# A change to a kernel

A Trainium2 kernel in raw Bass. Each change is traced through the code before it is run; then its result is given, and at the end why.

## The inputs

From the reference program:

~~~python
D_MODEL = 1024
BATCH = 1
SEQ = 1024
DEPTH = 2
CHUNK = 64
N_META = 16
S5_WIDTH = D_MODEL // 2
S5_GROUP = 16
S5_GROUPS = S5_WIDTH // S5_GROUP
S5_STATE = 64
S5_DT_MIN = 1e-3
S5_DT_MAX = 1e-1
DA_HEADS = 4
DA_HEAD_DIM = 64
DA_WIDTH = DA_HEADS * 2 * DA_HEAD_DIM
Q_BLOCK = 128
D_RNN = 1280
LRU_BLOCKS = 10
LRU_BLOCK_W = D_RNN // LRU_BLOCKS
CONV_WIDTH = 4
LRU_C = 8.0
N_GROUPS = 4
EXPERTS_PER_GROUP = 8
N_EXPERTS = N_GROUPS * EXPERTS_PER_GROUP
TOP_K_FINE = 2
D_EXPERT = 512
EXPERT_BLOCK = 128
ALPHA = (2 * DEPTH) ** 0.25
BETA = (8 * DEPTH) ** -0.25
LN_EPS = 1e-5
NEG_INF = -1e30
kernel_name = "hybrid_s5_diffattn_rglru_hmoe_block"
F32 = jnp.float32
~~~

The reference program's inputs, by name, type and shape:

~~~text
x: float32 [1, 1024, 1024]
meta: float32 [16, 1024]
l0_ln1_g: float32 [1024]
l0_ln1_b: float32 [1024]
l0_w_in: float32 [1024, 2048]
l0_s5_lambda_re: float32 [32, 64]
l0_s5_lambda_im: float32 [32, 64]
l0_s5_log_dt: float32 [32]
l0_s5_b_re: float32 [32, 64, 16]
l0_s5_b_im: float32 [32, 64, 16]
l0_s5_c_re: float32 [32, 16, 64]
l0_s5_c_im: float32 [32, 16, 64]
l0_s5_d: float32 [512]
l0_s5_w_glu: float32 [512, 512]
l0_s5_b_glu: float32 [512]
l0_da_lq1: float32 [64]
l0_da_lk1: float32 [64]
l0_da_lq2: float32 [64]
l0_da_lk2: float32 [64]
l0_da_subln_g: float32 [128]
l0_w_out: float32 [1024, 1024]
l0_ln2_g: float32 [1024]
l0_ln2_b: float32 [1024]
l0_moe_w_coarse: float32 [1024, 4]
l0_moe_b_coarse: float32 [4]
l0_moe_w_fine: float32 [4, 1024, 8]
l0_moe_b_fine: float32 [4, 8]
l0_moe_w_gate: float32 [32, 1024, 512]
l0_moe_w_up: float32 [32, 1024, 512]
l0_moe_w_down: float32 [32, 512, 1024]
l1_ln1_g: float32 [1024]
l1_ln1_b: float32 [1024]
l1_w_in: float32 [1024, 2560]
l1_conv_w: float32 [4, 1280]
l1_conv_b: float32 [1280]
l1_lru_w_a: float32 [10, 128, 128]
l1_lru_b_a: float32 [1280]
l1_lru_w_x: float32 [10, 128, 128]
l1_lru_b_x: float32 [1280]
l1_lru_lambda: float32 [1280]
l1_w_out: float32 [1280, 1024]
l1_ln2_g: float32 [1024]
l1_ln2_b: float32 [1024]
l1_moe_w_coarse: float32 [1024, 4]
l1_moe_b_coarse: float32 [4]
l1_moe_w_fine: float32 [4, 1024, 8]
l1_moe_b_fine: float32 [4, 8]
l1_moe_w_gate: float32 [32, 1024, 512]
l1_moe_w_up: float32 [32, 1024, 512]
l1_moe_w_down: float32 [32, 512, 1024]
~~~

## The kernel

This version passes the check below. Parts that the changes do not touch are left out, as marked.

~~~python
from contextlib import ExitStack
import numpy as np
import concourse.bass as bass
from concourse import mybir
P = 128
F32 = mybir.dt.float32
I32 = mybir.dt.int32
U32 = mybir.dt.uint32
ALU = mybir.AluOpType
ACT = mybir.ActivationFunctionType
AX_X = mybir.AxisListType.X
ds = bass.ds
D = 1024
KD = D // P
N_META = 16
SEQ = 1024
T = N_META + SEQ
TILES = [(0, N_META)] + [(N_META + P * i, P) for i in range(SEQ // P)]
NT = len(TILES)
DEPTH = 2
ALPHA = (2 * DEPTH) ** 0.25
LN_EPS = 1e-5
# ... lines 23 to 25 left out
HEADS = 4
HEAD_DIM = 64
LAM_INIT = 0.2
NEG = -1e30
LEAP = 4
STEPS = T // LEAP
# ... lines 32 to 35 left out
NE = GROUPS * PER_GROUP
# ... lines 37 to 43 left out
class Place:
    def __init__(self, nc, start):
        self.nc, self.at = nc, start
    def __call__(self, name, shape, dt=F32):
        self.at = (self.at + 31) // 32 * 32
        t = self.nc.alloc_sbuf_tensor_at(name, [P] + shape, dt, offset=self.at)
        self.at += int(np.prod(shape)) * 4
        assert self.at <= self.nc.sbuf_usable_end, (name, self.at)
        return t
class Order:
    def __init__(self, eng, sem):
        self.eng, self.sem, self.base, self.k = eng, sem, 0, 0
    def __call__(self, ins, wait=True):
# ... lines 57 to 68 left out
def bc(ap, n):
    return ap.unsqueeze(2).to_broadcast([ap.shape[0], ap.shape[1], n])
# ... lines 71 to 74 left out
        def _(pool):
            pool.memset(K.ident[:], 0.0).then_inc(made, 1)
            pool.wait_ge(made, 1)
            pool.affine_select(out=K.ident[:], in_=K.ident[:], compare_op=ALU.not_equal, fill=1.0, base=0,
                               pattern=[[-1, P]], channel_multiplier=1).then_inc(made, 1)
            pool.wait_ge(made, 2)
def s5_and_projections(nc, K, A):
    yT, qT, kT, v_rows = K.yT, K.qT, K.kT, K.v_rows
# ... lines 83 to 93 left out
    at = Place(nc, K.free_loop)
    u = at("s5_u", [S5_PAIRS, STEPS])
    loop_at = at.at
    X = [[at(f"s5_x{b}{c}", [4, 2, WIN + 1]) for c in range(2)] for b in range(2)]
# ... lines 98 to 112 left out
    S = lambda n: small[n][:]
# ... lines 114 to 118 left out
    sem = lambda n: K.sem("s5_" + n)
# ... lines 120 to 125 left out
     h_ready, y_ready, y_copied, glu_ready, sig_done, out_done, tokens_ready, dve_order, pool_order) = map(sem, (
        "a_ready", "a_copied", "w_re_ready", "w_im_ready", "w_turned", "w_copied", "dd_ready", "lag_ready", "lag_copied",
        "bu_ready", "bu_used", "g_ready", "h_ready", "y_ready", "y_copied", "glu_ready", "sig_done", "out_done", "tokens_ready", "dve_order",
        "pool_order"))
# ... lines 130 to 150 left out
    by_token = lambda t: t.rearrange("p (c j) -> p j c", j=LEAP)
    with ExitStack() as ctx:
        psum = lambda n: ctx.enter_context(nc.psum_tensor(n, [P, 512], F32))
        pa, py = [psum(f"s5_pa{i}") for i in range(2)], [psum(f"s5_py{i}") for i in range(2)]
        pb_all = ctx.enter_context(nc.psum_tensor("s5_pb", [P, 4, 512], F32))
        pb = [pb_all[:, i, :] for i in range(4)]
        block = ctx.enter_context(nc.Block())
        @block.sync
        def _(sp):
            for i in range(NT):
                src = meta if i == 0 else x[P * (i - 1):P * i, :]
                sp.dma_start(rows_of(i), src).then_inc(x_loaded[i], 16)
            sp.dma_start(ring[1][:], w_in[:, :, 512:1024]).then_inc(w_loaded[1], 16)
            sp.wait_ge(a_ready, N_U)
            sp.dma_start(ring[0][:], w_in[:, :, 1024:1536]).then_inc(w_loaded[2], 16)
            sp.wait_ge(a_ready, N_U + N_QK // 2)
            sp.dma_start(ring[1][:], w_in[:, :, 1536:2048]).then_inc(w_loaded[3], 16)
            sp.wait_ge(a_ready, N_U + N_QK)
            sp.dma_start(w_glu[:, 0:4, :], A["l0_s5_w_glu"].rearrange("(k p) c -> p k c", p=P)).then_inc(w_loaded[4], 16)
# ... lines 170 to 283 left out
        def _(act):
# ... lines 285 to 297 left out
            def turn(i):
                t0, m = TILES[i]
                act.wait_ge(x_turned, i + 1)
                for h in range(2):
                    act.copy(hT[:, 4 * h:4 * h + 4, :, t0 // LEAP:(t0 + m) // LEAP],
                             pb[2 * (i % 2) + h].rearrange("p (k t) -> p k t", k=4)[:, :, 0:m].rearrange("p k (c j) -> p k j c", j=LEAP)).then_inc(hT_copied, 1)
# ... lines 304 to 318 left out
            for c in range(2):
                for two in range(2):
                    rows = slice(64 * two, 64 * two + 64)
                    src = py[c][rows, :].rearrange("p (s two h) -> p s two h", two=2, h=16)[:, :, two, :]
                    act.mul(CA[rows, :, 0, c, 16 * two:16 * two + 16], src, (1.0, -1.0)[c]).then_inc(c_ready, 1)
            for s in range(S5_PAIRS):
                act.wait_ge(a_ready, s + 1)
                act.copy(u[:, s, :], pa[s % 2][:, 0:STEPS]).then_inc(a_copied, 1)
            for q in range(4):
                for c in range(2):
                    act.wait_ge(w_turned, 2 * q + c + 1)
                    act.copy(w_lhs[:, 4 * q:4 * q + 4, c, :], py[c][:].rearrange("p (s m) -> p s m", s=4)).then_inc(w_copied, 1)
            def bu(st):
                pass
            def lags(_):
                act.wait_ge(m_cleared, 1)
                for q in range(4):
                    act.wait_ge(lag_ready, q + 1)
                    lag = py[q % 2][:].rearrange("p (s d h) -> p s d h", s=4, d=LEAP)
                    for r in range(LEAP):
                        rows = slice(32 * r, 32 * r + 32)
                        act.copy(Mt[rows, 4 * q:4 * q + 4, LEAP - 1 - r:LEAP, :], lag[rows, :, 0:r + 1, :]).then_inc(lag_copied, 1)
            def chunk(n):
                f, j = n // LEAP, n % LEAP
                act.wait_ge(a_ready, N_U + n + 1)
                if f >= HEADS:
# ... lines 345 to 351 stand in the diff
                    act.activation(by_token(yT[:, t, :])[:, jo, :], py[jo % 2][:, 0:STEPS], ACT.Gelu_apprx_tanh).then_inc(y_copied, 1)
            def v(i):
                m = TILES[i][1]
                n = N_U + N_QK + i
                if i == 0:
                    act.wait_ge(h_ready, S5_STEPS)
                act.wait_ge(a_ready, n + 1)
                act.copy(v_rows[0:m, i, :], pa[n % 2][0:m, :]).then_inc(a_copied, 1)
            def glu(j):
# ... lines 361 to 363 left out
                for f in range(4):
                    act.wait_ge(glu_ready, 4 * j + f + 1)
                    act.activation(gate[:, f, o:o + c], pb[f][:, 0:c], ACT.Sigmoid, bias=b_glu[:, f:f + 1]).then_inc(sig_done, 1)
            for name, i in schedule():
                {"bu": bu, "lags": lags, "chunk": chunk, "y": y, "v": v, "glu": glu}[name](i)
            act.wait_ge(a_copied, N_U + N_QK + NT)
        @block.vector
        def _(dve):
            do = Order(dve, dve_order)
# ... lines 373 to 432 left out
            for two in range(2):
                rows = slice(64 * two, 64 * two + 64)
# ... lines 435 to 437 left out
            def square(cur, nxt):
                do(tt(msq[:, 0, :], cur[:, 0, :], cur[:, 0, :], ALU.mult), wait=False)
                do(tt(msq[:, 1, :], cur[:, 1, :], cur[:, 1, :], ALU.mult), wait=False)
                do(tt(msq[:, 2, :], cur[:, 0, :], cur[:, 1, :], ALU.mult))
                do(tt(nxt[:, 0, :], msq[:, 0, :], msq[:, 1, :], ALU.subtract), wait=False)
                do(tt(nxt[:, 1, :], msq[:, 2, :], msq[:, 2, :], ALU.add))
# ... lines 444 to 516 left out
        def _(pool):
# ... lines 518 to 531 left out
            for two in range(2):
                rows = slice(64 * two, 64 * two + 64)
                tt(w_state[rows, 1, :, :, 16 * two:16 * two + 16], by_state(g1)[rows], by_state(g2)[rows], ALU.add).then_inc(w_im_ready, 1)
# ... lines 535 to 537 left out
            for half in range(2):
                k0 = 1 + 2 * half
                power = lambda c: Ap[:, k0:k0 + 2, c, :].rearrange("p k s -> p s k").unsqueeze(3).to_broadcast([P, S5_PAIRS, 2, 32])
                out_of = lambda c: CA[:, :, 0, c, :].unsqueeze(2).to_broadcast([P, S5_PAIRS, 2, 32])
                for c, op in ((0, ALU.add), (1, ALU.subtract)):
                    do(tt(by_power(g1), out_of(c), power(0), ALU.mult), wait=False)
                    do(tt(by_power(g2), out_of(1 - c), power(1), ALU.mult))
                    do(tt(CA[:, :, k0:k0 + 2, c, :], by_power(g1), by_power(g2), op))
            pool.sem_inc(ca_ready, 1)
            for st in range(S5_STEPS):
                b, p0 = (st // 2) % 2, 2 * (st % 2)
                G = [X[b][c][:, p0:p0 + 2, :, 0:WIN] for c in range(2)]
                cj, sj = (t[:, 2 * st:2 * st + 2, 0:WIN].unsqueeze(2).to_broadcast([P, 2, 2, WIN]) for t in (cs, sn))
                pool.wait_ge(g_ready, st + 1)
                do(tt(tg[0][:], G[1], sj, ALU.mult), wait=False)
                do(tt(tg[1][:], G[0], sj, ALU.mult))
                do(tt(G[0], G[0], cj, ALU.mult), wait=False)
                do(tt(G[1], G[1], cj, ALU.mult))
                do(tt(G[0], G[0], tg[0][:], ALU.subtract), wait=False)
# ... lines 557 to 596 stand in the diff
            with nc.allow_non_contiguous_dma(reason="small parameters"):
                for i, n in enumerate(("lq1", "lk1", "lq2", "lk2")):
                    sp.dma_start(lq[i][:], A["l0_da_" + n].rearrange("(a d) -> a d", a=1).to_broadcast([P, HEAD_DIM])).then_inc(loaded, 16)
                sp.dma_start(g[:], A["l0_da_subln_g"].rearrange("(p a) -> p a", a=1)).then_inc(loaded, 16)
            load_w_out(sp, K, 0)
        @block.gpsimd
        def _(pool):
            pool.memset(hide[:], 0.0).then_inc(hide_made, 1)
# ... lines 605 to 823 stand in the diff
class Norm:
    def __init__(self, nc, K, name, at):
        self.K, self.nc = K, nc
        self.st, self.mv, self.ve, self.sd = (at(f"{name}_{n}", [w]) for n, w in (
            ("stats", 12), ("mean_var", 2), ("var_eps", 1), ("dev", 1)))
        self.rs, self.nm = at(name + "_rec_dev", [2]), at(name + "_neg_mean", [2])
        self.gain, self.bias = at(name + "_gain", [D]), at(name + "_bias", [D])
        self.var_ready, self.dev_ready, self.scales_ready, self.xn_ready, self.gained, self.h_ready, self.params = (
            K.sem(f"{name}_{n}") for n in ("var_ready", "dev_ready", "scales_ready", "xn_ready", "gained", "h_ready", "params"))
    def load(self, sp, gain, bias):
        for t, src in ((self.gain, gain), (self.bias, bias)):
            sp.dma_start(t[:], src.rearrange("(a d) -> a d", a=1).to_broadcast([P, D])).then_inc(self.params, 16)
    def statistics(self, dve, do, i):
        m = TILES[i][1]
# ... lines 838 to 841 left out
        dve.tensor_scalar(self.ve[0:m, :], self.mv[0:m, 1:2], LN_EPS, None, ALU.add).then_inc(self.var_ready, 1)
    def scales(self, dve, do, i):
        m, b = TILES[i][1], i % 2
# ... lines 845 to 847 left out
        do(dve.reciprocal(self.rs[0:m, b:b + 1], self.sd[0:m, :]))
        dve.tensor_scalar(self.nm[0:m, b:b + 1], self.mv[0:m, 0:1], self.rs[0:m, b:b + 1], -1.0, ALU.mult, ALU.mult).then_inc(self.scales_ready, 1)
# ... lines 850 to 856 left out
        act.activation(z, z, ACT.Identity, scale=self.rs[0:m, b:b + 1], bias=self.nm[0:m, b:b + 1]).then_inc(self.xn_ready, 1)
# ... lines 858 to 875 left out
def load_w_out(sp, K, layer):
    w, loaded = K.w_out[layer], K.w_out_loaded[layer]
# ... lines 878 to 880 left out
def project_and_norm(nc, K, A, layer, slices, at, residual):
    L = f"l{layer}"
# ... lines 883 to 886 left out
    sem = lambda n: K.sem(f"{L}_out_{n}")
    w_out, w_loaded = K.w_out[layer], K.w_out_loaded[layer]
    r_loaded, res_loaded = sem("r_loaded"), [sem("res_loaded0"), sem("res_loaded1")]
    o_ready, z_done, order, turned, hT_ready, lg_ready, lg_done, stored = map(sem, (
        "o_ready", "z_done", "order", "turned", "hT_ready", "lg_ready", "lg_done", "stored"))
    with ExitStack() as ctx:
        po = [[ctx.enter_context(nc.psum_tensor(f"{L}_po{b}{h}", [P, 512], F32)) for h in range(2)] for b in range(2)]
        pt = [ctx.enter_context(nc.psum_tensor(f"{L}_pt{h}", [P, 4, P], F32)) for h in range(2)]
        pl = ctx.enter_context(nc.psum_tensor(f"{L}_pl", [P, 36], F32))
        block = ctx.enter_context(nc.Block())
# ... lines 897 to 916 left out
        def _(pe):
# ... lines 918 to 923 left out
            def turn(i):
                m = TILES[i][1]
                pe.wait_ge(norm.h_ready, i + 1)
                for k in range(KD):
                    last = pe.transpose(pt[k // 4][:, k % 4, 0:m], K.H[0:m, i, P * k:P * k + P], K.ident[0:m, 0:m])
                last.then_inc(turned, 1)
# ... lines 930 to 951 left out
        def _(act):
            for i in range(NT + 1):
                if i >= 1:
                    m = TILES[i - 1][1]
                    act.wait_ge(turned, i)
                    for h in range(2):
                        act.copy(hT[:, 4 * h:4 * h + 4, 0:m], pt[h][:, :, 0:m]).then_inc(hT_ready, 1)
                if i < NT:
                    norm.act(act, i)
# ... lines 961 to 985 left out
        def _(pool):
            for i in range(NT - 1):
                norm.add_bias(pool, i)
HALF = 64
# ... lines 990 to 993 left out
NOVER = 30
NCOL = MAIN + NOVER
MAX_HALVES = T // HALF
NO_ROW = 1.0e6
UNITS, EARLY_UNITS = 8, 6
# ... lines 999 to 1007 left out
        self.big, self.rank, self.column, self.x, self.at = big, rank, column, x, at
# ... lines 1009 to 1018 left out
    seen, last = [], {}
# ... lines 1020 to 1025 left out
        last[it.e] = n
    return items, seen, last
def expert_buffers(nc, K, layer):
    L = f"l{layer}"
    at = Place(nc, K.base)
    E = K.E = Kept(nc)
# ... lines 1032 to 1035 left out
    E.loaded = [nc.alloc_semaphore(f"{L}_unit_loaded{i}") for i in range(UNITS)]
# ... lines 1037 to 1049 left out
def route(nc, K, layer):
    L = f"l{layer}"
    expert_buffers(nc, K, layer)
    at = Place(nc, K.E.free - (UNITS - EARLY_UNITS) * KD * F * 4)
    n = lambda name, shape, dt=F32: at(f"{L}_rt_{name}", shape, dt)
    iota, slots, rev, thr, tok = n("iota", [P]), n("slots", [P]), n("rev", [8]), n("thr", [MAX_HALVES]), n("tok", [NT])
    tri, ones, valid, lower = n("tri", [P]), n("ones", [P]), n("valid", [NT]), n("lower", [1])
    cm, vm, dif, G, v4 = n("cm", [NT]), n("vm", [NT]), n("dif", [NT, 4]), n("G", [NT, 4]), n("v4", [NT, 4])
    pg, f48, sel, v8 = n("pg", [NT]), n("f48", [NT, 4, 8]), n("sel", [NT, 8]), n("v8", [NT, 8])
    top = [n("top1", [NT]), n("top2", [NT])]
# ... lines 1060 to 1066 left out
    sq = n("sq", [NE, NE])
    places = n("places", [2, NT, NE])
    qf, add = n("qf", [NT, NE]), n("add", [NT, NE])
# ... lines 1070 to 1073 left out
    ov = n("ov", [NOVER])
    ind, ind2 = (t[:].rearrange("p i j -> p (i j)")[:, 0:NOVER * NE].rearrange("p (i j) -> p i j", j=NE) for t in (Pm, sq))
    sem = lambda x: K.sem(f"{L}_rt_{x}")
    made, order, exp_in, exp_done, m_ready, cum_ready, r_ready, r_used, tab_ready, ranked = map(sem, (
# ... lines 1078 to 1080 left out
    with nc.psum_tensor(L + "_p_cum", [P, 2, 512], F32) as pc, nc.psum_tensor(L + "_p_tab", [P, 3, NCOL], F32) as ptab, nc.Block() as block:
        @block.sync
        def _(sp):
            sp.wait_ge(ranked, 1)
            for u in range(EARLY_UNITS):
                if u % 3 == 0:
                    e = rank_register(sp, K, u // 3)
                load_unit(sp, K.E, u, e, K.E.loaded[u])
        @block.gpsimd
        def _(pool):
            kw = dict(allow_small_or_imprecise_dtypes=True)
# ... lines 1092 to 1105 left out
        def _(act):
            act.wait_ge(exp_in, 1)
            act.activation(dif[:], dif[:], ACT.Exp).then_inc(exp_done, 1)
            act.wait_ge(exp_in, 2)
            act.activation(e2[:], e2[:], ACT.Exp).then_inc(exp_done, 1)
# ... lines 1111 to 1123 left out
        def _(dve):
# ... lines 1125 to 1197 left out
            by_token = lambda v: v[:].unsqueeze(1).to_broadcast([P, NT, NE])
# ... lines 1199 to 1225 left out
            for h in range(2):
                rows = slice(HALF * h, HALF * h + HALF)
# ... lines 1228 to 1244 left out
def main_experts(nc, K, layer):
    L = f"l{layer}"
    E = K.E
    at = Place(nc, E.free)
    n = lambda name, shape, dt=F32: at(f"{L}_ex_{name}", shape, dt)
    K.ex = ex = {}
# ... lines 1251 to 1263 left out
    sem = lambda x: K.sem(f"{L}_main_{x}")
    pair = lambda x: [sem(x + "0"), sem(x + "1")]
    gathered, scattered = map(pair, ("gathered", "scattered"))
    x_turned, xT_a, xT_v, g_ready, u_ready, silu_done, hid_done, h_turned, hT_ready, ya_ready, yv_ready, y_a, y_v, paced = map(sem, (
        "x_turned", "xT_a", "xT_v", "g_ready", "u_ready", "silu_done", "hid_done", "h_turned", "hT_ready", "ya_ready", "yv_ready",
        "y_a", "y_v", "paced"))
    with ExitStack() as ctx:
        psum = lambda x, s: ctx.enter_context(nc.psum_tensor(f"{L}_main_{x}", s, F32))
        pg, pu, ph = psum("pg", [P, 512]), psum("pu", [P, 512]), psum("ph", [P, 4, P])
        px, py = [psum(f"px{i}", [P, 4, P]) for i in range(2)], [psum(f"py{i}", [P, 512]) for i in range(2)]
        block = ctx.enter_context(nc.Block())
# ... lines 1275 to 1442 left out
def over_experts(nc, K, layer):
    L = f"l{layer}"
# ... lines 1445 to 1448 left out
    sem = lambda x: K.sem(f"{L}_over_{x}")
    pair = lambda x: [sem(x + "0"), sem(x + "1")]
    loaded = [pair(x) for x in ("g_loaded", "u_loaded", "d_loaded")]
    gathered, scattered = map(pair, ("gathered", "scattered"))
    x_turned, xT_a, xT_v, g_ready, u_ready, silu_done, hid_done, h_turned, hT_ready, y_ready, y_a, idx_done, paced, over_done = map(sem, (
        "x_turned", "xT_a", "xT_v", "g_ready", "u_ready", "silu_done", "hid_done", "h_turned", "hT_ready", "y_ready",
        "y_a", "idx_done", "paced", "over_done"))
    with ExitStack() as ctx:
        psum = lambda x, s: ctx.enter_context(nc.psum_tensor(f"{L}_over_{x}", s, F32))
        pg, pu, ph, py = psum("pg", [P, 256]), psum("pu", [P, 256]), psum("ph", [P, 2, P]), psum("py", [P, 512])
        px = [psum(f"px{i}", [P, 4, P]) for i in range(2)]
        block = ctx.enter_context(nc.Block())
# ... lines 1461 to 1477 left out
        def _(sp):
            def step(i, j, par):
                e = sp.value_load(K.over[0:1, ds(j, 1)], min_val=0, max_val=NE - 1)
                if not (isinstance(j, int) and j < 2):
                    sp.wait_ge(y_ready, j - 1)
                for kind in range(3):
                    load_unit(sp, E, 3 * par + kind, e, loaded[kind][par])
            each(sp, step)
# ... lines 1486 to 1534 left out
        def _(act):
            def step(i, j, par):
                act.wait_ge(x_turned, j + 1)
                act.copy(xT[par][:, 0:4, 0:HALF], px[0][:, :, 0:HALF]).then_inc(xT_a, 1)
                act.wait_ge(g_ready, j + 1)
                act.activation(sil[:, 0:256], pg[:], ACT.Silu).then_inc(silu_done, 1)
                act.wait_ge(y_ready, j + 1)
                act.wait_ge(idx_done, 3 * j + 3)
                act.mul(yb[par][:, 0:512], py[:], gc[par][:, 0:1]).then_inc(y_a, 1)
            each(act, step)
        @block.vector
        def _(dve):
            def step(i, j, par):
                dve.wait_ge(x_turned, j + 1)
                dve.tensor_copy(xT[par][:, 4:8, 0:HALF], px[1][:, :, 0:HALF]).then_inc(xT_v, 1)
                dve.wait_ge(u_ready, j + 1)
                dve.wait_ge(silu_done, j + 1)
                dve.tensor_tensor(hid[par][:, 0:256], sil[:, 0:256], pu[:], ALU.mult).then_inc(hid_done, 1)
                dve.wait_ge(h_turned, j + 1)
                dve.tensor_copy(hT[:, 0:2, :], ph[:]).then_inc(hT_ready, 1)
            each(dve, step)
def combine_and_norm(nc, K, A, layer):
    L, lastl = f"l{layer}", layer == DEPTH - 1
    at = Place(nc, K.base)
    K.hT = None if lastl else at("h2T", [KD, T])
# ... lines 1560 to 1562 left out
    sem = lambda n: K.sem(f"{L}_cb_{n}")
    y_loaded = [sem(f"y_loaded{i}") for i in range(YB)]
    y_summed, z_done, order, turned, hT_ready, stored = map(sem, ("y_summed", "z_done", "order", "turned", "hT_ready", "stored"))
    with ExitStack() as ctx:
        pt = [[ctx.enter_context(nc.psum_tensor(f"{L}_cpt{b}{h}", [P, 4, P], F32)) for h in range(2)] for b in range(2)]
        block = ctx.enter_context(nc.Block())
        @block.sync
        def _(sp):
            norm.load(sp, A[L + "_ln2_g"], A[L + "_ln2_b"])
            for i in range(1 if lastl else 0, NT):
                t0, m = TILES[i]
                sp.wait_ge(norm.h_ready, i + 1)
                out = K.out[t0 - N_META:t0 - N_META + m, :] if lastl else K.h2_dram[t0:t0 + m, :]
                sp.dma_start(out, K.H[0:m, i, :]).then_inc(stored, 16)
            sp.wait_ge(stored, 16 * (NT - 1 if lastl else NT))
# ... lines 1578 to 1606 left out
        def _(pe):
            if not lastl:
                for i in range(NT):
                    m = TILES[i][1]
                    pe.wait_ge(norm.h_ready, i + 1)
                    if i >= 2:
                        pe.wait_ge(hT_ready, 2 * (i - 1))
                    for k in range(KD):
                        last = pe.transpose(pt[i % 2][k // 4][:, k % 4, 0:m], K.H[0:m, i, P * k:P * k + P], K.ident[0:m, 0:m])
                    last.then_inc(turned, 1)
# ... lines 1617 to 1637 left out
    at = Place(nc, K.free_hT)
    K.y1T = at("y1T", [NB, T])
    K.free_y1T = at.at
# ... lines 1641 to 1650 left out
    sem = lambda n: K.sem("lru_" + n)
    loaded, w_loaded = sem("loaded"), [sem("w_loaded0"), sem("w_loaded1")]
# ... lines 1653 to 1661 left out
        pa = [ctx.enter_context(nc.psum_tensor(f"lru_pa{i}", [P, 512], F32)) for i in range(2)]
        block = ctx.enter_context(nc.Block())
# ... lines 1664 to 1704 left out
        def _(pe):
            with pe.Fori(0, NB // 2) as i:
                for par in range(2):
                    products(pe, i, 2 * i + par, par)
# ... lines 1709 to 1727 left out
        def _(act):
            for counted in (rec_copied, gelu_done, sig_done):
                act.sem_inc(counted, 1)
            act.wait_ge(z_in, 1)
            act.activation(m1[:], m1[:], ACT.Exp, scale=-1.0).then_inc(z_exp, 1)
            with act.Fori(0, NB // 2) as i:
                for par in range(2):
                    acts(act, 2 * i + par, par)
# ... lines 1736 to 1800 left out
    def sem(self, name):
        self.sems.append(self.nc.alloc_semaphore(name))
        return self.sems[-1]
# ... lines 1804 to 1807 left out
def hybrid_block_kernel(nc, A, out):
    K = Kept(nc)
    K.A = A
    K.out = out.rearrange("a b d -> (a b) d")
    scratch = lambda n, rows: nc.dram_tensor(n, [rows, D], F32, kind="Internal").ap()
    K.h1_dram, K.h2_dram, K.y_dram = scratch("h1_rows", T), scratch("h2_rows", T), scratch("expert_rows", 2 * T)
    at = Place(nc, nc.sbuf_base)
    K.ident, K.logits = at("ident", [P]), at("logits", [NT, 36])
    K.tok_idx, K.half_row, K.gates = at("tok_idx", [NCOL], U32), at("half_row", [NCOL], U32), at("gates", [NCOL])
    K.x_idx, K.big_row, K.big_gate = at("x_idx", [N_X], U32), at("big_row", [N_BIG], U32), at("big_gate", [N_BIG])
    K.rank_expert, K.over = at("rank_expert", [NE], I32), at("over", [NOVER + 1], I32)
    K.base = at.at
    H_BYTES = NT * D * 4
    K.h_at = (nc.sbuf_usable_end - H_BYTES) // 32 * 32
    K.H = nc.alloc_sbuf_tensor_at("H", [P, NT, D], F32, offset=K.h_at)
    W_BYTES = [KD * D * 4, NB * D * 4]
    K.w_out0_at, K.w_out1_at = ((K.h_at - w) // 32 * 32 for w in W_BYTES)
    K.w_out = [Place(nc, K.w_out0_at)("w_out0", [KD, D]), Place(nc, K.w_out1_at)("w_out1", [NB, D])]
    K.w_out_loaded = [nc.alloc_semaphore(f"w_out{i}_loaded") for i in range(2)]
    at = Place(nc, K.base)
    K.yT = at("yT", [4, T])
    K.free_yT = at.at
    K.qT, K.kT, K.v_rows = at("qT", [HEADS, T]), at("kT", [HEADS, T]), at("v_rows", [NT, 512])
    K.free_loop = at.at
# ... lines 1832 to 1848 left out
    K.free_hT = K.base + KD * T * 4
# ... lines 1850 to 1872 left out
~~~

## The check

Each version is built for the chip and then run in the instruction-level simulator with its race detector on. The run must end, and the outputs must be finite and agree with the reference within bounds. A version can fail by a data race, a semaphore race, a deadlock, NaN or inf, wrong values, a read of memory that it has not written, or a refusal by the build. The simulator fills memory that was never written with NaN and refuses most reads of bytes that still belong to an earlier tile.

## Change 1, to the kernel above

~~~diff
--- before.py
+++ after.py
@@ -345,7 +345,7 @@
                     act.wait_ge(bu_ready, K_NEEDS[f - HEADS])
                 if n == 0:
                     act.wait_ge(lag_ready, 4)
-                act.copy(by_token((qT if f < HEADS else kT)[:, f % HEADS, :])[:, j, :], pa[n % 2][:, 0:STEPS]).then_inc(a_copied, 1)
+                act.mul(by_token((qT if f < HEADS else kT)[:, f % HEADS, :])[:, j, :], pa[n % 2][:, 0:STEPS], -HEAD_DIM ** -0.5 if f < HEADS else 1.0).then_inc(a_copied, 1)
             def y(t):
                 for jo in range(LEAP):
                     act.wait_ge(y_ready, LEAP * t + jo + 1)
@@ -557,40 +557,39 @@
                 do(tt(G[1], G[1], tg[1][:], ALU.add))
                 pool.sem_inc(h_ready, 1)
 def attention(nc, K, A):
-    at = Place(nc, K.free_loop)
+    at, top = Place(nc, K.free_loop), Place(nc, K.h_at)
     K.daT = at("daT", [HEADS, T])
     K.free_da = at.at
-    top = Place(nc, K.h_at)
-    v_rows = K.v_rows
-    probs = [[top(f"prob{b}{c}", [T]) for c in range(2)] for b in range(2)]
-    w = at("w_rows", [T])
-    tail_sb = at("scores_tail_sb", [2, N_META])
-    mx2, l2 = at("row_max2", [2]), at("row_sum2", [2, 2])
-    wT = at("w_cols", [NT, P])
+    PROBS, LAG = 3, 2
+    probs = [[at(f"prob{b}{c}", [T]) for c in range(2)] for b in range(PROBS)]
+    w = [top(f"w_rows{i}", [T]) for i in range(2)]
+    wT = [at(f"w_cols{i}", [NT, P]) for i in range(2)]
+    tail_sb, mx2 = at("scores_tail_sb", [2, N_META]), at("row_min2", [2])
+    l2 = at("row_sum2", [2, 2, 2])
+    mn, l, r, nl = at("row_min", [4]), at("row_sum", [PROBS, 2]), at("row_rec", [4, 2]), at("row_nl", [2])
     hide, ones = at("hide", [P]), at("ones64", [64])
     lq = [at(f"lq{i}", [HEAD_DIM]) for i in range(4)]
-    ldot, lexp, nlam = at("ldot", [2]), at("lexp", [2]), at("nlam", [1])
-    prod = at("lprod", [HEAD_DIM])
-    mx, nb, r, nl = at("row_max", [2]), at("row_bias", [2]), at("row_rec", [2]), at("row_nl", [1])
-    sums = [at(f"row_sum{b}", [2]) for b in range(2)]
+    ldot, lexp, nlam, prod = at("ldot", [2]), at("lexp", [2]), at("nlam", [1]), at("lprod", [HEAD_DIM])
+    sq, ss, rs, g = at("o_sq", [2, P]), at("o_ss", [NT, HEADS]), at("o_rs", [NT, HEADS]), at("subln", [1])
     assert at.at <= K.w_out0_at
-    o_sb, sq = top("o_rows", [NT, 512]), top("o_sq", [2 * P])
-    ss, rs, g = top("o_ss", [NT * HEADS]), top("o_rs", [NT * HEADS]), top("subln", [1])
-    scale = HEAD_DIM ** -0.5
+    o_sb = top("o_rows", [NT, 512])
     sem = lambda n: K.sem("da_" + n)
-    (loaded, hide_made, lam_ready, s_ready, nb_ready, exp_done, w_ready, tp_ready, tp_copied, o_ready, o_copied,
-     dve_order, lexp_done, tp_clear, met, tail_done) = map(sem, (
-        "loaded", "hide_made", "lam_ready", "s_ready", "nb_ready", "exp_done", "w_ready", "tp_ready",
-        "tp_copied", "o_ready", "o_copied", "dve_order", "lexp_done", "tp_clear", "met", "tail_done"))
-    GRP = [i // 4 + 1 for i in range(NT)]
-    TPH = sum(GRP)
-    WIDE = 1024
-    tp_at = lambda qi: sum(GRP[:qi])
+    (loaded, hide_made, lam_ready, lexp_done, s_ready, mn_ready, exp_done, w_ready, turned, turned_a, turned_v, o_ready, o_copied,
+     squared, dve_order, tail_done, tail_made) = map(sem, (
+        "loaded", "hide_made", "lam_ready", "lexp_done", "s_ready", "mn_ready", "exp_done", "w_ready", "turned", "turned_a",
+        "turned_v", "o_ready", "o_copied", "squared", "dve_order", "tail_done", "tail_made"))
+    ms_ready, sd_ready, on_ready, oT_ready, oT_copied, g_ready = map(sem, ("ms_ready", "sd_ready", "on_ready", "oT_ready", "oT_copied", "g_ready"))
+    WIDE, PER = 1024, 4
+    units = [(hd, qi) for hd in range(HEADS - 1) for qi in range(NT)] + [(HEADS - 1, qi) for qi in reversed(range(NT))]
+    U = len(units)
+    groups = [-(-(qi + 1) // PER) for _, qi in units]
+    first_group = [sum(groups[:u]) for u in range(U + 1)]
+    tails = [sum(qi == NT - 1 for _, qi in units[:u]) for u in range(U + 1)]
     with ExitStack() as ctx:
-        S = [ctx.enter_context(nc.psum_tensor(f"scores{c}", [P, WIDE], F32)) for c in range(2)]
-        tail = ctx.enter_context(nc.psum_tensor("scores_tail", [P, 2, N_META], F32))
-        tps = [ctx.enter_context(nc.psum_tensor(f"tp{i}", [P, 4, P], F32)) for i in range(2)]
-        po = ctx.enter_context(nc.psum_tensor("po", [P, 512], F32))
+        S = [ctx.enter_context(nc.psum_tensor(f"scores{i}", [P, WIDE], F32)) for i in range(3)]
+        tp = ctx.enter_context(nc.psum_tensor("turned_w", [P, PER, P], F32))
+        out_bank = ctx.enter_context(nc.psum_tensor("weighed", [P, 512], F32))
+        po, tail = out_bank[:, 0:P], out_bank[:, P:P + 2 * N_META].rearrange("p (c n) -> p c n", c=2)
         block = ctx.enter_context(nc.Block())
         @block.sync
         def _(sp):
@@ -605,219 +604,212 @@
             pool.memset(ones[:], 1.0).then_inc(hide_made, 1)
             pool.wait_ge(hide_made, 2)
             for c in range(2):
-                pool.memset(hide[64 * c:64 * c + 1, 0:64], NEG).then_inc(hide_made, 1)
+                pool.memset(hide[64 * c:64 * c + 1, 0:64], -NEG).then_inc(hide_made, 1)
             pool.wait_ge(hide_made, 4)
-        def scores(pe, hd, par, qi):
-            q0, m = TILES[qi]
+        def cuts(u):
+            q0, m = TILES[units[u][1]]
             n = q0 + m
-            cuts = list(range(0, n, 512)) + [n]
-            def columns(c, a, b):
-                r = slice(64 * c, 64 * c + 64)
-                place = lambda a, b: S[c][0:m, a:b] if a < WIDE else tail[0:m, c, a - WIDE:b - WIDE]
-                lo = max(a, n - 64) if qi else b
-                if lo > a:
-                    last = pe.matmul(place(a, min(lo, b)), K.qT[r, hd, q0:q0 + m], K.kT[r, hd, a:min(lo, b)], start=True, stop=True)
-                if lo < b:
-                    pe.matmul(place(lo, b), K.qT[r, hd, q0:q0 + m], K.kT[r, hd, lo:b], start=True, stop=False)
-                    last = pe.matmul(place(lo, b), hide[r, 0:m], ones[r, 0:b - lo], start=False, stop=True)
-                return last
-            if n > WIDE:
-                for c in range(2):
-                    columns(c, WIDE, n).then_inc(tail_done, 1)
-                    if c == 0:
-                        pe.wait_ge(tail_done, 2 * hd + 1)
-            for c in range(2):
-                if qi == 0:
-                    pe.wait_ge(exp_done, 1 + hd * NT * 2)
-                    pe.sem_inc(met, 1)
-                else:
-                    pe.wait_ge(exp_done, 1 + (hd * NT + qi) * 2 + c - 1)
-                for a, b in zip(cuts, cuts[1:]):
-                    if a < WIDE:
-                        last = columns(c, a, b)
-                last.then_inc(s_ready, 1)
-        def turn_w(pe, hd, par, qi):
-            q0, m = TILES[qi]
-            pe.wait_ge(w_ready, 1 + hd * NT + qi + 1)
-            for gq in range(GRP[qi]):
-                pe.wait_ge(tp_copied, 1 + hd * TPH + tp_at(qi) + gq - 1)
-                tp = tps[(par * TPH + tp_at(qi) + gq) % 2]
-                if qi == 0:
-                    pe.sem_inc(met, 1)
-                for kt in range(4 * gq, min(4 * gq + 4, qi + 1)):
-                    k0, kk = TILES[kt]
-                    last = pe.transpose(tp[0:kk, kt % 4, 0:m], w[0:m, k0:k0 + kk], K.ident[0:m, 0:m])
-                last.then_inc(tp_ready, 1)
-        def weigh(pe, hd, par, qi):
-            q0, m = TILES[qi]
-            pe.wait_ge(tp_copied, 1 + hd * TPH + tp_at(qi) + GRP[qi])
-            pe.wait_ge(o_copied, 1 + hd * NT + qi)
-            if qi == 0:
-                pe.sem_inc(met, 1)
-            for kt in range(qi + 1):
-                kk = TILES[kt][1]
-                last = pe.matmul(po[0:m, 0:P], wT[0:kk, kt, 0:m], v_rows[0:kk, kt, P * hd:P * hd + P], start=kt == 0, stop=kt == qi)
-            last.then_inc(o_ready, 1)
+            ends = list(range(0, n, 512)) + [n]
+            return q0, m, n, list(zip(ends, ends[1:]))
         @block.tensor
         def _(pe):
-            pe.sem_inc(tp_ready, 1)
             pe.wait_ge(hide_made, 4)
-            pe.wait_ge(tp_clear, 2)
-            def head(hd, par):
-                for qi in range(NT):
-                    if qi == 0:
-                        scores(pe, hd, par, 0)
-                    if qi + 1 < NT:
-                        scores(pe, hd, par, qi + 1)
-                    if qi:
-                        weigh(pe, hd, par, qi - 1)
-                    turn_w(pe, hd, par, qi)
-                weigh(pe, hd, par, NT - 1)
-            for hd in range(HEADS):
-                head(hd, hd % 2)
-        def exps(act, hd, qi, c):
-            q0, m = TILES[qi]
-            n = q0 + m
-            if c == 0:
-                act.wait_ge(w_ready, 1 + hd * NT + qi - 1)
-            act.wait_ge(nb_ready, (hd * NT + qi) * 2 + c + 1)
-            prob, kw = probs[qi % 2][c], dict(bias=nb[0:m, c:c + 1], scale=scale)
-            if n <= WIDE:
-                act.activation(prob[0:m, 0:n], S[c][0:m, 0:n], ACT.Exp, accum_out=sums[qi % 2][0:m, c:c + 1], **kw).then_inc(exp_done, 1)
-            else:
-                act.activation(prob[0:m, 0:WIDE], S[c][0:m, :], ACT.Exp, accum_out=l2[0:m, c, 0:1], **kw)
-                act.activation(prob[0:m, WIDE:n], tail_sb[0:m, c, :], ACT.Exp, accum_out=l2[0:m, c, 1:2], **kw).then_inc(exp_done, 1)
-        def copies(act, hd, par, qi):
-            m = TILES[qi][1]
-            for gq in range(GRP[qi]):
-                act.wait_ge(tp_ready, 1 + hd * TPH + tp_at(qi) + gq + 1)
-                tp = tps[(par * TPH + tp_at(qi) + gq) % 2]
-                n = min(4, qi + 1 - 4 * gq)
-                act.copy(wT[:, 4 * gq:4 * gq + n, 0:m], tp[:, 0:n, 0:m]).then_inc(tp_copied, 1)
-        @block.scalar
-        def _(act):
-            act.sem_inc(tp_copied, 1)
-            act.sem_inc(exp_done, 1)
-            act.wait_ge(lam_ready, 2)
-            act.activation(lexp[:], ldot[:], ACT.Exp).then_inc(lexp_done, 1)
-            def head(hd, par):
-                for qi in range(NT):
-                    if qi == 0:
-                        exps(act, hd, 0, 0)
-                        exps(act, hd, 0, 1)
-                    if qi + 1 < NT:
-                        exps(act, hd, qi + 1, 0)
-                    copies(act, hd, par, qi)
-                    if qi + 1 < NT:
-                        exps(act, hd, qi + 1, 1)
-            for hd in range(HEADS):
-                head(hd, hd % 2)
-        def maxima(dve, do, hd, qi):
-            q0, m = TILES[qi]
-            n = q0 + m
-            for c in range(2):
-                dve.wait_ge(s_ready, (hd * NT + qi) * 2 + c + 1)
-                if n <= WIDE:
-                    do(dve.tensor_reduce(mx[0:m, c:c + 1], S[c][0:m, 0:n], AX_X, ALU.max))
-                else:
-                    if c == 0:
-                        do(dve.tensor_copy(tail_sb[0:m, :, :], tail[0:m, :, :]))
-                    do(dve.tensor_reduce(mx2[0:m, 0:1], S[c][0:m, :], AX_X, ALU.max), wait=False)
-                    do(dve.tensor_reduce(mx2[0:m, 1:2], tail_sb[0:m, c, :], AX_X, ALU.max))
-                    do(dve.tensor_reduce(mx[0:m, c:c + 1], mx2[0:m, :], AX_X, ALU.max))
-                dve.tensor_scalar(nb[0:m, c:c + 1], mx[0:m, c:c + 1], -scale, None, ALU.mult).then_inc(nb_ready, 1)
-        def combine(dve, do, hd, qi):
-            q0, m = TILES[qi]
-            n = q0 + m
-            dve.wait_ge(exp_done, 1 + (hd * NT + qi) * 2 + 2)
-            prob, l = probs[qi % 2], sums[qi % 2]
-            if n > WIDE:
-                do(dve.tensor_reduce(l[0:m, :], l2[0:m, :, :], AX_X, ALU.add))
-            do(dve.reciprocal(r[0:m, :], l[0:m, :]))
-            do(dve.tensor_tensor(nl[0:m, :], r[0:m, 1:2], nlam[0:m, :], ALU.mult))
-            do(dve.tensor_scalar(prob[1][0:m, 0:n], prob[1][0:m, 0:n], nl[0:m, 0:1], None, ALU.mult))
-            dve.wait_ge(tp_ready, 1 + hd * TPH + tp_at(qi))
-            dve.scalar_tensor_tensor(out=w[0:m, 0:n], in0=prob[0][0:m, 0:n], scalar=r[0:m, 0:1], in1=prob[1][0:m, 0:n],
-                                     op0=ALU.mult, op1=ALU.add).then_inc(w_ready, 1)
-        def out_copy(dve, hd, qi):
-            m = TILES[qi][1]
-            dve.wait_ge(o_ready, hd * NT + qi + 1)
-            dve.tensor_copy(o_sb[0:m, qi, P * hd:P * hd + P], po[0:m, 0:P]).then_inc(o_copied, 1)
-        @block.vector
-        def _(dve):
-            do = Order(dve, dve_order)
-            dve.sem_inc(w_ready, 1)
-            dve.sem_inc(o_copied, 1)
-            for tp in tps:
-                dve.memset(tp[:], 0.0).then_inc(tp_clear, 1)
-            do(dve.memset(o_sb[:, 0, :], 0.0))
-            dve.wait_ge(loaded, 80)
-            dve.tensor_tensor_reduce(prod[:], lq[0][:], lq[1][:], 1.0, 0.0, ALU.mult, ALU.add, ldot[:, 0:1]).then_inc(lam_ready, 1)
-            dve.wait_ge(lam_ready, 1)
-            dve.tensor_tensor_reduce(prod[:], lq[2][:], lq[3][:], 1.0, 0.0, ALU.mult, ALU.add, ldot[:, 1:2]).then_inc(lam_ready, 1)
-            dve.wait_ge(lexp_done, 1)
-            do(dve.tensor_tensor(nlam[:], lexp[:, 1:2], lexp[:, 0:1], ALU.subtract))
-            do(dve.tensor_scalar(nlam[:], nlam[:], -LAM_INIT, None, ALU.add))
-            def head(hd):
-                for qi in range(NT):
-                    if qi == 0:
-                        maxima(dve, do, hd, 0)
-                    combine(dve, do, hd, qi)
-                    if qi + 1 < NT:
-                        maxima(dve, do, hd, qi + 1)
-                    if qi:
-                        out_copy(dve, hd, qi - 1)
-                out_copy(dve, hd, NT - 1)
-            for hd in range(HEADS):
-                head(hd)
-            dve.wait_ge(o_copied, 1 + HEADS * NT)
-    with nc.psum_tensor("p_oT", [P, 2, 4, P], F32) as ps, nc.Block() as block:
-        ms_ready, sd_ready, on_ready, oT_ready, oT_copied, g_ready = map(sem, ("ms_ready", "sd_ready", "on_ready", "oT_ready", "oT_copied", "g_ready"))
-        order2, squared = sem("dve_order2"), sem("squared")
-        sq_a = probs[0][0]
-        BY_ACT = NT // 2
-        @block.vector
-        def _(dve):
-            do = Order(dve, order2)
-            do(dve.tensor_scalar(g[:], g[:], 1.0 - LAM_INIT, None, ALU.mult), wait=False)
-            for i in range(BY_ACT, NT):
-                for h in range(HEADS):
-                    o = o_sb[:, i, P * h:P * h + P]
-                    do(dve.tensor_tensor_reduce(sq[:, P * ((HEADS * i + h) % 2):P * ((HEADS * i + h) % 2) + P], o, o, 1.0, 0.0, ALU.mult, ALU.add, ss[:, HEADS * i + h:HEADS * i + h + 1]), wait=h == HEADS - 1 or h == 1)
-            dve.wait_ge(squared, HEADS * BY_ACT)
-            dve.tensor_scalar(ss[:], ss[:], 1.0 / P, LN_EPS, ALU.mult, ALU.add).then_inc(ms_ready, 1)
-            dve.wait_ge(sd_ready, 1)
-            do(dve.reciprocal(rs[:], rs[:]))
-            ov = o_sb[:].rearrange("p i (h e) -> p (i h) e", h=HEADS)
-            for i in range(NT):
-                v = ov[:, HEADS * i:HEADS * i + HEADS, :]
-                dve.tensor_tensor(v, v, bc(rs[:, HEADS * i:HEADS * i + HEADS], P), ALU.mult).then_inc(on_ready, 1)
-            dve.wait_ge(on_ready, NT)
-        @block.scalar
-        def _(act):
-            for n in range(HEADS * BY_ACT):
-                i, h = n // HEADS, n % HEADS
-                if n >= 2:
-                    act.wait_ge(squared, n - 1)
-                act.activation(sq_a[:, P * (n % 2):P * (n % 2) + P], o_sb[:, i, P * h:P * h + P], ACT.Square,
-                               accum_out=ss[:, n:n + 1]).then_inc(squared, 1)
-            act.wait_ge(ms_ready, 1)
-            act.activation(rs[:], ss[:], ACT.Sqrt).then_inc(sd_ready, 1)
-            act.wait_ge(order2, 1)
-            for i in range(NT):
-                q0, m = TILES[i]
-                act.wait_ge(oT_ready, i + 1)
-                act.mul(K.daT[:, :, q0:q0 + m], ps[:, i % 2, :, 0:m], g[:, 0:1]).then_inc(oT_copied, 1)
-        @block.tensor
-        def _(pe):
+            def scores(u):
+                hd, qi = units[u]
+                q0, m, n, parts = cuts(u)
+                if u:
+                    pe.wait_ge(exp_done, 2 * u - 1)
+                if n > WIDE and u > LAG + 1:
+                    pe.wait_ge(o_copied, u - LAG - 1)
+                rows = [slice(64 * c, 64 * c + 64) for c in range(2)]
+                if n > WIDE:
+                    for c in range(2):
+                        pe.matmul(tail[0:m, c, :], K.qT[rows[c], hd, q0:q0 + m], K.kT[rows[c], hd, WIDE:n], start=True, stop=False)
+                        pe.matmul(tail[0:m, c, :], hide[rows[c], 0:m], ones[rows[c], 0:n - WIDE], start=False, stop=True).then_inc(tail_made, 1)
+                        pe.wait_ge(tail_made, 2 * tails[u] + c + 1)
+                for a, b in reversed(parts):
+                    if a >= WIDE:
+                        continue
+                    place = lambda c, a, b: S[(2 * u + c) % 3][0:m, a:b]
+                    lo = max(a, n - 64) if qi else b
+                    for c in range(2):
+                        last = pe.matmul(place(c, a, b), K.qT[rows[c], hd, q0:q0 + m], K.kT[rows[c], hd, a:b], start=True, stop=lo >= b)
+                        if lo >= b and a == 0:
+                            last.then_inc(s_ready, 1)
+                    if lo < b:
+                        for c in range(2):
+                            last = pe.matmul(place(c, lo, b), hide[rows[c], 0:m], ones[rows[c], 0:b - lo], start=False, stop=True)
+                            if a == 0:
+                                last.then_inc(s_ready, 1)
+            def turn(u, j):
+                hd, qi = units[u]
+                q0, m = TILES[qi]
+                n = first_group[u] + j
+                if j == 0:
+                    pe.wait_ge(w_ready, u + 1)
+                if n:
+                    pe.wait_ge((turned_a, turned_v)[(n - 1) % 2], (n - 1) // 2 + 1)
+                for kt in range(PER * j, min(PER * j + PER, qi + 1)):
+                    k0, kk = TILES[kt]
+                    last = pe.transpose(tp[0:kk, kt % PER, 0:m], w[u % 2][0:m, k0:k0 + kk], K.ident[0:m, 0:m])
+                last.then_inc(turned, 1)
+            def weigh(u, j):
+                hd, qi = units[u]
+                m = TILES[qi][1]
+                n = first_group[u] + j
+                pe.wait_ge((turned_a, turned_v)[n % 2], n // 2 + 1)
+                if j == 0 and u:
+                    pe.wait_ge(o_copied, u)
+                if j == 0 and tails[min(u + LAG + 2, U)]:
+                    pe.wait_ge(tail_done, tails[min(u + LAG + 2, U)])
+                for kt in range(PER * j, min(PER * j + PER, qi + 1)):
+                    kk = TILES[kt][1]
+                    last = pe.matmul(po[0:m, :], wT[u % 2][0:kk, kt, 0:m], K.v_rows[0:kk, kt, P * hd:P * hd + P], start=kt == 0, stop=kt == qi)
+                if j == groups[u] - 1:
+                    last.then_inc(o_ready, 1)
+            for u in range(-1, U + LAG):
+                if u + 1 < U:
+                    scores(u + 1)
+                for j in range(max(groups)):
+                    if 0 <= u - LAG + 1 < U and j < groups[u - LAG + 1]:
+                        turn(u - LAG + 1, j)
+                    if 0 <= u - LAG < U and j < groups[u - LAG]:
+                        weigh(u - LAG, j)
             for i in range(NT):
                 q0, m = TILES[i]
                 pe.wait_ge(on_ready, i + 1)
                 if i >= 2:
                     pe.wait_ge(oT_copied, i - 1)
                 for h in range(HEADS):
-                    last = pe.transpose(ps[:, i % 2, h, 0:m], o_sb[0:m, i, P * h:P * h + P], K.ident[0:m, 0:m])
+                    last = pe.transpose(S[i % 2][:, P * h:P * h + m], o_sb[0:m, i, P * h:P * h + P], K.ident[0:m, 0:m])
                 last.then_inc(oT_ready, 1)
+        def copies(eng, op, u, parity, done):
+            qi = units[u][1]
+            m = TILES[qi][1]
+            for j in range(groups[u]):
+                n = first_group[u] + j
+                if n % 2 != parity:
+                    continue
+                eng.wait_ge(turned, n + 1)
+                if u >= 2:
+                    eng.wait_ge(o_ready, u - 1)
+                k0, k1 = PER * j, min(PER * j + PER, qi + 1)
+                whole = [k for k in range(k0, k1) if TILES[k][1] == P]
+                if k0 == 0:
+                    ins = op(wT[u % 2][0:N_META, 0, 0:m], tp[0:N_META, 0, 0:m])
+                    if not whole:
+                        ins.then_inc(done, 1)
+                if whole:
+                    op(wT[u % 2][:, whole[0]:k1, 0:m], tp[:, whole[0] - k0:k1 - k0, 0:m]).then_inc(done, 1)
+        @block.scalar
+        def _(act):
+            act.wait_ge(lam_ready, 2)
+            act.activation(lexp[:], ldot[:], ACT.Exp).then_inc(lexp_done, 1)
+            def exps(u, c):
+                q0, m, n, _ = cuts(u)
+                x = 2 * u + c
+                if u >= PROBS and c == 0:
+                    act.wait_ge(w_ready, u - PROBS + 1)
+                act.wait_ge(mn_ready, x + 1)
+                s, prob, kw = S[x % 3], probs[u % PROBS][c], dict(bias=mn[0:m, x % 4:x % 4 + 1], scale=-1.0)
+                if n <= WIDE:
+                    act.activation(prob[0:m, 0:n], s[0:m, 0:n], ACT.Exp, accum_out=l[0:m, u % PROBS, c:c + 1], **kw).then_inc(exp_done, 1)
+                else:
+                    act.activation(prob[0:m, 0:WIDE], s[0:m, :], ACT.Exp, accum_out=l2[0:m, tails[u] % 2, c, 0:1], **kw)
+                    act.activation(prob[0:m, WIDE:n], tail_sb[0:m, c, :], ACT.Exp, accum_out=l2[0:m, tails[u] % 2, c, 1:2], **kw).then_inc(exp_done, 1)
+            def out(u):
+                hd, qi = units[u]
+                m = TILES[qi][1]
+                act.wait_ge(o_ready, u + 1)
+                act.mul(o_sb[0:m, qi, P * hd:P * hd + P], po[0:m, :], r[0:m, u % 4, 0:1]).then_inc(o_copied, 1)
+            for u in range(-1, U + LAG):
+                if u + 1 < U:
+                    exps(u + 1, 0)
+                if 0 <= u - LAG + 1 < U:
+                    copies(act, act.copy, u - LAG + 1, 0, turned_a)
+                if u + 1 < U:
+                    exps(u + 1, 1)
+                if 0 <= u - LAG < U:
+                    out(u - LAG)
+            act.wait_ge(ms_ready, 1)
+            act.activation(rs[:], ss[:], ACT.Sqrt).then_inc(sd_ready, 1)
+            act.wait_ge(g_ready, 1)
+            for i in range(NT):
+                q0, m = TILES[i]
+                act.wait_ge(oT_ready, i + 1)
+                act.mul(K.daT[:, :, q0:q0 + m], S[i % 2][:, 0:512].rearrange("p (h q) -> p h q", h=HEADS)[:, :, 0:m], g[:, 0:1]).then_inc(oT_copied, 1)
+        @block.vector
+        def _(dve):
+            do = Order(dve, dve_order)
+            do(dve.memset(ss[:], 0.0), wait=False)
+            do(dve.memset(o_sb[:, 0, :], 0.0))
+            dve.wait_ge(loaded, 80)
+            dve.tensor_tensor_reduce(prod[:], lq[0][:], lq[1][:], 1.0, 0.0, ALU.mult, ALU.add, ldot[:, 0:1]).then_inc(lam_ready, 1)
+            dve.wait_ge(lam_ready, 1)
+            dve.tensor_tensor_reduce(prod[:], lq[2][:], lq[3][:], 1.0, 0.0, ALU.mult, ALU.add, ldot[:, 1:2]).then_inc(lam_ready, 1)
+            dve.tensor_scalar(g[:], g[:], 1.0 - LAM_INIT, None, ALU.mult).then_inc(g_ready, 1)
+            dve.wait_ge(lexp_done, 1)
+            do(dve.tensor_tensor(nlam[:], lexp[:, 1:2], lexp[:, 0:1], ALU.subtract))
+            do(dve.tensor_scalar(nlam[:], nlam[:], -LAM_INIT, None, ALU.add))
+            def minimum(u, c):
+                q0, m, n, _ = cuts(u)
+                x = 2 * u + c
+                s = S[x % 3]
+                dve.wait_ge(s_ready, x + 1)
+                if x >= 4:
+                    dve.wait_ge(exp_done, x - 3)
+                if n <= WIDE:
+                    dve.tensor_reduce(mn[0:m, x % 4:x % 4 + 1], s[0:m, 0:n], AX_X, ALU.min).then_inc(mn_ready, 1)
+                else:
+                    if c == 0:
+                        dve.wait_ge(w_ready, max(u - 1, 0))
+                        dve.tensor_copy(tail_sb[0:m, :, :], tail[0:m, :, :]).then_inc(tail_done, 1)
+                        dve.wait_ge(tail_done, tails[u] + 1)
+                    do(dve.tensor_reduce(mx2[0:m, 0:1], s[0:m, :], AX_X, ALU.min), wait=False)
+                    do(dve.tensor_reduce(mx2[0:m, 1:2], tail_sb[0:m, c, :], AX_X, ALU.min))
+                    dve.tensor_reduce(mn[0:m, x % 4:x % 4 + 1], mx2[0:m, :], AX_X, ALU.min).then_inc(mn_ready, 1)
+                    dve.wait_ge(mn_ready, x + 1)
+            def combine(u):
+                q0, m, n, _ = cuts(u)
+                dve.wait_ge(exp_done, 2 * u + 2)
+                prob, lu, ru = probs[u % PROBS], l[0:m, u % PROBS, :], r[0:m, u % 4, :]
+                if n > WIDE:
+                    do(dve.tensor_reduce(lu, l2[0:m, tails[u] % 2, :, :], AX_X, ALU.add))
+                if u >= 4:
+                    dve.wait_ge(o_copied, u - 3)
+                do(dve.reciprocal(ru, lu))
+                do(dve.scalar_tensor_tensor(out=nl[0:m, u % 2:u % 2 + 1], in0=lu[:, 0:1], scalar=nlam[0:m, :], in1=ru[:, 1:2], op0=ALU.mult, op1=ALU.mult))
+                if u >= 2:
+                    dve.wait_ge(turned, first_group[u - 1])
+                dve.scalar_tensor_tensor(out=w[u % 2][0:m, 0:n], in0=prob[1][0:m, 0:n], scalar=nl[0:m, u % 2:u % 2 + 1], in1=prob[0][0:m, 0:n],
+                                         op0=ALU.mult, op1=ALU.add).then_inc(w_ready, 1)
+            def square(u):
+                hd, qi = units[u]
+                m = TILES[qi][1]
+                dve.wait_ge(o_copied, u + 1)
+                if u >= 2:
+                    dve.wait_ge(squared, u - 1)
+                o = o_sb[0:m, qi, P * hd:P * hd + P]
+                dve.tensor_tensor_reduce(sq[0:m, u % 2, :], o, o, 1.0, 0.0, ALU.mult, ALU.add, ss[0:m, qi, hd:hd + 1]).then_inc(squared, 1)
+            for u in range(-1, U + LAG + 1):
+                if u + 1 < U:
+                    minimum(u + 1, 0)
+                if 0 <= u < U:
+                    combine(u)
+                if u + 1 < U:
+                    minimum(u + 1, 1)
+                if 0 <= u - LAG + 1 < U:
+                    copies(dve, dve.tensor_copy, u - LAG + 1, 1, turned_v)
+                if 0 <= u - LAG - 1 < U:
+                    square(u - LAG - 1)
+            dve.wait_ge(squared, U)
+            dve.tensor_scalar(ss[:], ss[:], 1.0 / P, LN_EPS, ALU.mult, ALU.add).then_inc(ms_ready, 1)
+            dve.wait_ge(sd_ready, 1)
+            do(dve.reciprocal(rs[:], rs[:]))
+            for i in range(NT):
+                v = o_sb[:, i, :].rearrange("p (h e) -> p h e", h=HEADS)
+                dve.tensor_tensor(v, v, bc(rs[:, i, :], P), ALU.mult).then_inc(on_ready, 1)
+            dve.wait_ge(on_ready, NT)
 def load_rows(eng, buf, source, i, sem):
     m = TILES[i][1]
     eng.dma_start(buf[0:m, :], source(i)).then_inc(sem, 16)
~~~

### Trace

1. Hunks.
 - `chunk`: the q copy becomes `act.mul` by `-HEAD_DIM ** -0.5`, and the k copy is multiplied by 1.0. It touches qT, kT and `a_copied`.
 - `attention` setup: three prob pairs, two `w`, two `wT`, rings `mn`, `l`, `r`, `nl`, `l2`. PSUM is three `S` of two banks, one `turned_w`, and one `weighed` shared by `po` and `tail`.
 - Body: maxima become minima. Units run over (head, tile) with head 3 reversed. `LAG = 2`. Copies of `tp` alternate between ScalarE and VectorE. Normalisation joins the same block.

2. Algebra. `-HEAD_DIM ** -0.5` parses as -(64**-0.5) = -0.125, so S holds the negated scaled score. `hide` now adds +1e30. `bias=mn`, `scale=-1.0` gives exp(score − max). `w = prob0 + nl*prob1` with nl = l0·nlam/l1, and `out` multiplies by `r[...,0:1]` = 1/l0. This yields p0/l0 + nlam·p1/l1, and nlam = −lambda as before. Closed.

3. Space. PSUM: 3·2 + 1 + 1 = 8 banks, which is exactly the whole. SBUF below `w_out0_at`: daT 16640, probs 24960, wT 9216, and about 4 KB of small tiles. Above free_loop that is about 55 KB; below it yT, qT, kT and v_rows take 68352. `w_out0_at` is about 36864 + 32768 under the usable end, so with 208 KiB usable it is near 143 KB against about 126 KB with the base tiles. `top` uses 8320 + 18432 = 26752 of the 36864 bytes of H. Fits.

4. `scores` and its banks. Unit u writes x = 2u and 2u+1 into S[x%3]; the earlier owners are x−3, the later of them 2u−2. `pe.wait_ge(exp_done, 2 * u - 1)` covers x up to 2u−2. u=1: S[2] is free, and S[0] needs x=0, count 1. u=35: count 69 covers x=68. The two row halves (c = 0, 1) of one unit go to different S tensors, so within a unit no two row tiles share a bank of S. Each part is within a 512-column bank; `start` clears that bank and the `hide` matmul adds to set bits.

5. Does every unit raise `s_ready` twice? qi=0: lo = b = 16, first branch. qi=4: parts (512,528) and (0,512), lo = 464 for a=0, second branch. qi=5: lo = 592 ≥ 512, so a=0 uses the first branch. qi=8: (512,1024) has lo = 976, and a=0 uses the first branch. One increment per c, c=0 before c=1. Matmuls finish in program order, as the Trainium skill's TensorE page states, so earlier parts are also complete.

6. `tail` shares a bank with `po`; could a `start` there destroy a running `po` sum, or collide? Tail units are 8, 17, 26 and 27. All j of weigh(u−LAG) are issued within one loop pass, with no `scores` between, so clearing bits falls between groups.
 - Before the tail of unit 8, the last weigh is weigh(4); `o_copied >= 5` means out(4) is done.
 - c=0 and c=1 come from different row tiles. The PSUM page warns against this in one bank, but `pe.wait_ge(tail_made, 2 * tails[u] + c + 1)` separates them.
 - VectorE's read of tail: weigh(5) waits `tails[9]` = 1 on `tail_done`, so no `po` write runs beside it, and out(5) comes later still.
 - Units 26 and 27 are adjacent: before scores(27), weigh(23) waited `tails[27]` = 3, so tail 26 has been read.

7. `tail_sb` for 26 and 27. minimum(27,0) waits `w_ready >= 26`, which covers combine(25) only; `exp_done >= 51` covers x=50; scores(27) waits 53, x=52. Can exps(26,1), x=53, still be reading `tail_sb`? scores(27) also waits `o_copied >= 24`, that is out(23). On ScalarE pass 25 runs exps(26,0), copies(24), exps(26,1), out(23). ScalarE's queue is strict FIFO per the Trainium skill, so out(23) completing puts exps(26,1) behind it, and `s_ready` carries that to VectorE. Closed, though by a long path. `l2` slots: units 26 and 27 use 0 and 1.

8. `tp` and `wT`. Group n waits the copy of n−1: `(turned_a, turned_v)[(n - 1) % 2]`, count (n−1)//2+1. n=1 waits turned_a 1; n=2 waits turned_v 1. Each `copies` raises `done` once per group: for kt=0 alone through `ins`, else on the second copy of the same queue. Rows read are 0:16 for tile 0 and all 128 for whole tiles, columns 0:m, exactly what `turn` wrote; the removed memsets are not needed. wT[u%2] is rewritten after `o_ready >= u-1`, meaning weigh(u−2) is done.

9. Rings.
 - probs and l: exps(u,0) waits `w_ready >= u-2`, combine(u−3).
 - w[u%2]: `turned >= first_group[u-1]`, the turns of unit u−2.
 - mn[x%4]: exp x−4 is done through count x−3.
 - r[u%4]: out(u−4) through `o_copied >= u-3`.
 - nl: both users are VectorE, and the value is waited through `do`.
 - `mx2`: the last reader is followed by a `mn_ready` wait.

10. Deadlock, pass v. PE: scores(v+1) needs exps(v,0) and, for tails, out(v−3), both from ScalarE pass v−1. turn(v−1) needs combine(v−1), VectorE pass v−1. weigh(v−2,0) needs out(v−3) and the tail copy in minimum(v+1,0), which depends on scores(v+1), issued earlier. ScalarE: exps(v+1,0) needs minimum(v+1,0) and combine(v−2); copies(v−1) need turns in pass v. VectorE: combine(v) needs exps(v,1), pass v−1; minimum(v+1,1) needs `s_ready` and x up to 2v−1; odd copies need turns, whose even copies ScalarE makes without waiting for later VectorE work. No backward edge. At v = U+1 PE and ScalarE finish unit 35; VectorE runs one pass more for square(35).

11. Normalisation. `ss` is cleared and `o_sb[:, 0, :]` zeroed, so tile 0's unused rows are finite. `squared` reaches U = 36. `sq[u%2]` waits u−1. Transposes into S start after `on_ready`, behind every exp; pairs alternate S[0] and S[1], and `oT_copied >= i-1` guards reuse. `g` is scaled after `loaded` 80 and waited through `g_ready`. Columns beyond m are neither written nor read.

12. Legality. Every operand of VectorE starts at partition 0. Each PSUM-reading instruction has one PSUM tensor. GpSimd touches only SBUF. `po[0:m, :]` and `r[0:m, u % 4, 0:1]` are an ordinary scaled copy out of PSUM by a per-partition pointer.

13. No fault has been found. The riskiest access is the rewrite of `tail_sb` for unit 27 against exps(26,1), closed by `pe.wait_ge(o_copied, u - LAG - 1)` with ScalarE's order. Forecast: the version should pass.

Verdict before the run: it passes the check (chance of passing: 84 in 100).

### Result

The version passed the check. It also gave the right result on a Trainium2 chip.

## Why change 1 passed

A near version failed with a data race:

~~~text
RaceCondition: Single-core race (core 0)
READ(row_sum2_2667) without proper synchronization with prior op WRITE(row_sum2_2667) which is Activation instruction #266, but this READ is only synchronized with Activation instructions through #265.
Prior Instruction I-3851 : ACT Activation wait:S[da_mn_ready]>=55 out=[dt.float32@prob00_2655_set:[[1040, 128], [1, 1024]], dt.float32@row_sum2_2667_set:[[4, 128], [1, 1]]] in=[dt.float32@scores0_set:[[1024, 128], [1, 1024]], dt.float32@row_min_2668_set+2:[[4, 128], [1, 1]], -1, 0] func=ActivationFunctionType.Exp 
[cut]
~~~

From that version to this one:

~~~diff
--- before.py
+++ after.py
@@ -566,5 +566,5 @@
     wT = [at(f"w_cols{i}", [NT, P]) for i in range(2)]
     tail_sb, mx2 = at("scores_tail_sb", [2, N_META]), at("row_min2", [2])
-    l2 = at("row_sum2", [2, 2])
+    l2 = at("row_sum2", [2, 2, 2])
     mn, l, r, nl = at("row_min", [4]), at("row_sum", [PROBS, 2]), at("row_rec", [4, 2]), at("row_nl", [2])
     hide, ones = at("hide", [P]), at("ones64", [64])
@@ -716,6 +716,6 @@
                     act.activation(prob[0:m, 0:n], s[0:m, 0:n], ACT.Exp, accum_out=l[0:m, u % PROBS, c:c + 1], **kw).then_inc(exp_done, 1)
                 else:
-                    act.activation(prob[0:m, 0:WIDE], s[0:m, :], ACT.Exp, accum_out=l2[0:m, c, 0:1], **kw)
-                    act.activation(prob[0:m, WIDE:n], tail_sb[0:m, c, :], ACT.Exp, accum_out=l2[0:m, c, 1:2], **kw).then_inc(exp_done, 1)
+                    act.activation(prob[0:m, 0:WIDE], s[0:m, :], ACT.Exp, accum_out=l2[0:m, tails[u] % 2, c, 0:1], **kw)
+                    act.activation(prob[0:m, WIDE:n], tail_sb[0:m, c, :], ACT.Exp, accum_out=l2[0:m, tails[u] % 2, c, 1:2], **kw).then_inc(exp_done, 1)
             def out(u):
                 hd, qi = units[u]
@@ -775,5 +775,5 @@
                 prob, lu, ru = probs[u % PROBS], l[0:m, u % PROBS, :], r[0:m, u % 4, :]
                 if n > WIDE:
-                    do(dve.tensor_reduce(lu, l2[0:m, :, :], AX_X, ALU.add))
+                    do(dve.tensor_reduce(lu, l2[0:m, tails[u] % 2, :, :], AX_X, ALU.add))
                 if u >= 4:
                     dve.wait_ge(o_copied, u - 3)
~~~

The weak place is `l2`, the split row sum of units whose rows exceed `WIDE`. These are units 8, 17, 26 and 27; reversing head 3 makes the last two adjacent.

On VectorE, combine(26) reads `l2` after `dve.wait_ge(exp_done, 2 * u + 2)`, count 54, which covers x=53. ScalarE's exps(27,0) waits only `w_ready >= 25`, that is combine(24), and `mn_ready >= 55`. Minimum(27,0), which gives that 55, stands before combine(26), so exps(27,0) can write while combine(26) reads.

The near version had one `l2`. Its message fits: the writer waits `S[da_mn_ready]>=55`, reads `scores0` (54 % 3 = 0) and `row_min` at +2 (54 % 4), and fills `prob00` (27 % 3 = 0), so it is exps(27,0). The reader is cut off; it is likely combine(26), ordered only through the previous activation.

Here `l2[0:m, tails[u] % 2, c, 0:1]` gives unit 26 slot 0 (`tails` = 2) and unit 27 slot 1 (`tails` = 3). Earlier owners are far off: exps(26,0) waits combine(23), past unit 8, and exps(27,0) waits combine(24), past unit 17. The deciding rule is from the code and message: with no barrier between, a read on one engine needs a wait ordering it against each write of the same bytes by another engine.

The trace in hindsight. The forecast was right. The real risk got one clause in step 7, "units 26 and 27 use 0 and 1". That is true and sufficient, but combine(26) against exps(27,0) was never traced, and step 13 named `tail_sb` as riskiest. The `tail_sb` path of step 7 recounts correctly (51, 53, 24).

Step 8 is false in "else on the second copy of the same queue": groups with j ≥ 1 issue a single copy, which carries the increment; only j = 0 with whole tiles issues two. Its count of one increment per group stands.

The simulator pass settles there the long `tail_sb` path of step 7 and the deadlock walk of step 10; the chip run showed a right result.

To carry over. When a change reorders work so that two users of a scratch tile become adjacent in a pipeline that runs ahead, check that the next write waits for the previous read, or that the two take different slots, as `tails[u] % 2` does here.
